# A change to a kernel

A Trainium2 kernel in raw Bass. Each change is traced through the code before it is run; then its result is given, and at the end why.

## The inputs

From the reference program:

~~~python
D_MODEL = 2048
BATCH = 1
SEQ = 512
DEPTH = 1
DEC_BATCH = 8
DEC_SEQ = 8
PAST_LEN = 4096
PAGE_SIZE = 128
D_SSM = D_MODEL // 2
SSM_GROUP_CH = 16
SSM_GROUPS = D_SSM // SSM_GROUP_CH
SSM_STATE = 64
DT_MIN = 1e-3
DT_MAX = 1e-1
D_CONV = D_MODEL // 2
CONV_WIDTH = 3
N_IN = 2 * D_SSM + 4 * D_CONV + 2 * D_MODEL
SPLIT_POINTS = (D_SSM, 2 * D_SSM, 2 * D_SSM + D_CONV, 2 * D_SSM + 2 * D_CONV,
                2 * D_SSM + 3 * D_CONV, 2 * D_SSM + 4 * D_CONV,
                2 * D_SSM + 4 * D_CONV + D_MODEL)
DN_ALPHA = (2 * DEPTH) ** 0.25
DN_BETA = (8 * DEPTH) ** -0.25
LN_EPS = 1e-5
kernel_name = 's5_shortconv_gated_hybrid_step'
_drawn_inputs = setup_inputs
def setup_inputs(seed: int = 0) -> dict:
    key = jax.random.key(seed)
    ks = jax.random.split(key, 24)
    f32 = jnp.float32
    nrm = lambda k, shape, s: jax.random.normal(k, shape, f32) * s
    G, P, GC = SSM_GROUPS, SSM_STATE, SSM_GROUP_CH
    x_prompt = nrm(ks[0], (BATCH, SEQ, D_MODEL), 1.0)
    x_sample = nrm(ks[1], (DEC_BATCH, DEC_SEQ, D_MODEL), 1.0)
    state_ssm_re = nrm(ks[2], (DEPTH, DEC_BATCH, G, P), 0.3)
    state_ssm_im = nrm(ks[3], (DEPTH, DEC_BATCH, G, P), 0.3)
    state_conv = nrm(ks[4], (DEPTH, DEC_BATCH, CONV_WIDTH - 1, D_CONV), 1.0)
    w_in = nrm(ks[5], (DEPTH, D_MODEL, N_IN), D_MODEL ** -0.5)
    ssm_a_re = -0.5 + nrm(ks[6], (DEPTH, G, P), 0.01)
    n_idx = jnp.arange(P, dtype=f32) * math.pi
    ssm_a_im = n_idx + nrm(ks[7], (DEPTH, G, P), 0.01)
    ssm_log_dt = jax.random.uniform(ks[8], (DEPTH, G), f32,
                                    math.log(DT_MIN), math.log(DT_MAX))
    ssm_b_re = nrm(ks[9], (DEPTH, G, P, GC), (2 * GC) ** -0.5)
    ssm_b_im = nrm(ks[10], (DEPTH, G, P, GC), (2 * GC) ** -0.5)
    ssm_c_re = nrm(ks[11], (DEPTH, G, GC, P), P ** -0.5)
    ssm_c_im = nrm(ks[12], (DEPTH, G, GC, P), P ** -0.5)
    ssm_d = nrm(ks[13], (DEPTH, D_SSM), 1.0)
    w_glu = nrm(ks[14], (DEPTH, D_SSM, D_SSM), D_SSM ** -0.5)
    w_out_a = nrm(ks[15], (DEPTH, D_SSM, D_MODEL), DN_BETA * D_SSM ** -0.5)
    conv_w = nrm(ks[16], (DEPTH, CONV_WIDTH, D_CONV), CONV_WIDTH ** -0.5)
    w_out_c = nrm(ks[17], (DEPTH, D_CONV, D_MODEL), DN_BETA * D_CONV ** -0.5)
    w_o = nrm(ks[18], (DEPTH, D_MODEL, D_MODEL), DN_BETA * D_MODEL ** -0.5)
    ln_g = 1.0 + nrm(ks[19], (DEPTH, D_MODEL), 0.01)
    ln_b = nrm(ks[20], (DEPTH, D_MODEL), 0.01)
    return {'x_prompt': x_prompt, 'x_sample': x_sample,
            'state_ssm_re': state_ssm_re, 'state_ssm_im': state_ssm_im,
            'state_conv': state_conv, 'w_in': w_in,
            'ssm_a_re': ssm_a_re, 'ssm_a_im': ssm_a_im, 'ssm_log_dt': ssm_log_dt,
            'ssm_b_re': ssm_b_re, 'ssm_b_im': ssm_b_im,
            'ssm_c_re': ssm_c_re, 'ssm_c_im': ssm_c_im, 'ssm_d': ssm_d,
            'w_glu': w_glu, 'w_out_a': w_out_a, 'conv_w': conv_w,
            'w_out_c': w_out_c, 'w_o': w_o, 'ln_g': ln_g, 'ln_b': ln_b}
def setup_inputs(seed=0):
    import zlib
    import numpy as np
    out = dict(_drawn_inputs(seed))
    spreads = {}
    factors = {'ssm_a_re': 4.312,
     'ssm_c_re': 5.743,
     'ssm_c_im': 5.844,
     'w_glu': 4.853,
     'ln_g': 5.808,
     'ln_b': 5.738}
    for name, (base, spread) in spreads.items():
        noise = np.random.default_rng([zlib.crc32(name.encode()), seed]).standard_normal(out[name].shape)
        drawn = base * np.exp(spread * noise) if base else spread * noise
        out[name] = __import__('jax').numpy.asarray(drawn.astype(out[name].dtype))
    for name, factor in factors.items():
        out[name] = (out[name] * factor).astype(out[name].dtype)
    return out
~~~

## The kernel

This version passes the check below. Parts that the changes do not touch are left out, as marked.

~~~python
import numpy as np
import concourse.bass as bass
import concourse.mybir as mybir
from concourse.alu_op_type import AluOpType as ALU
F32 = mybir.dt.float32
F32R = mybir.dt.float32r
I32 = mybir.dt.int32
ACT = mybir.ActivationFunctionType
P = 128
D_MODEL = 2048
D_SSM = 1024
D_CONV = 1024
SEQ = 512
DEC_B = 8
DEC_T = 8
TOK = SEQ + DEC_B * DEC_T
TH = TOK // 2
KH = 8
KX = D_MODEL // P
NB = D_SSM // P
PAIRS = 32
STATE = 64
GC = 16
FINE = 16
COARSE = SEQ // FINE
SCAN_ENDS = 1 + DEC_B
ALPHA = float(2.0 ** 0.25)
LN_EPS = 1e-5
GELU_C = 0.044715
GELU_S = 2.0 * float(np.sqrt(2.0 / np.pi))
ROT_P = 2 * FINE + 2 * COARSE
C0 = 4 * 2 * 32
H0 = 4 * 2 * DEC_B
HOST_W = C0 + H0 + 1
CONV_W = 3 + 2 * DEC_B
QPAD = SEQ + 2 + DEC_B * (DEC_T + 2)
SETUP = PAIRS + NB * STATE
H_U = 0
H_CONV = H_U + 2 * NB
H_OUTC = H_CONV + 8 * NB
H_GLU = H_OUTC + 3 * KX
H_OUTA = H_GLU + 3 * NB
H_O = H_OUTA + 3 * KX
HALVES = H_O + 2 * KX
S_CONV = NB
S_OUTC = S_CONV + 4 * NB
S_GLU = S_OUTC + 2 * KX
S_OUTA = S_GLU + 2 * NB
S_O = S_OUTA + 2 * KX
POOL_BLOCKS = list(range(2, KX - 1, 3))
DVE_BLOCKS = [n for n in range(KX) if n not in POOL_BLOCKS]
MAGIC = 12582912.0
LOG2E = 1.4426950408889634
LN2_HI = 0.693359375
LN2_LO = -2.12194440e-4
TWO_PI = 2.0 * np.pi
PI_A = 6.28125
PI_B = float(np.float32(np.round((TWO_PI - PI_A) * 2.0 ** 20) / 2.0 ** 20))
PI_C = float(TWO_PI - PI_A - PI_B)
PI_LESS = 3.1415925
U_STORES = 16 * 5
B_STORES = 16 * 4 * NB
CONV_BU, CONV_C = (2, 5, 8, 11), (9, 15)
OUTC_BU, OUTC_C = (2, 4, 6, 8), (8, 11)
CONV_KEEP = (5, 8, 11, 14)
OUTC_KEEP = (5, 7, 9, 11)
class Steps:
    def __init__(self, sem, start=0):
        self.sem, self.base, self.k = sem, start, 0
    def at(self, base):
        self.base, self.k = base, 0
    def mark(self, ins):
        ins.then_inc(self.sem, 1)
        self.k += 1
    def value(self):
        return self.base + self.k
def build(nc, d):
    sb = lambda name, shape, dt=F32: nc.alloc_sbuf_tensor(name, shape, dt)
    sem = nc.alloc_semaphore
# ... lines 80 to 85 left out
    mask2 = sb("mask2", [P, 2])
    scan_mask = sb("scan_mask", [P, TOK])
    ones = sb("ones", [P, P])
# ... lines 89 to 94 left out
        def __init__(self, at):
            self.at = at
# ... lines 97 to 111 left out
    bb = r("bb", [P, NB, 2, STATE])
    bb_hi = r("bb_hi", [P, NB, 2, 2, STATE], F32R)
    bb_lo = r("bb_lo", [P, NB, 2, 2, STATE], F32R)
# ... lines 115 to 117 left out
    rot_all = r("rot_all", [P, PAIRS * ROT_P])
    mag_all = r("mag_all", [P, PAIRS])
    after_setup = r.at
    par3 = r("par3", [P, 3, SETUP])
    b_par = r("b_par", [P, 2, NB * STATE])
    s_dt, s_mag, s_x, s_k, s_f, s_p, s_c, s_s = (r(f"set{i}", [P, SETUP]) for i in range(8))
    s_i = r("s_i", [P, SETUP], I32)
    setup_end = r.at
    r = Region(after_setup)
    table1 = r("table1", [P, 2, TOK])
    bu = [r(f"bu{i}", [P, 2, TOK]) for i in range(2)]
# ... lines 129 to 147 left out
    host_blk = r("host_blk", [P, HOST_W])
# ... lines 149 to 171 left out
    acc = nc.alloc_psum_tensor("acc", [P, 2, 2, 512], F32)
    bu_ps = nc.alloc_psum_tensor("bu_ps", [P, 2, 512], F32)
    y_ps = nc.alloc_psum_tensor("y_ps", [P, 2, 512], F32)
    def halves_of(ps):
        return ps[:, :, 0:TH]
    def two(ap):
        return ap.rearrange("p (t n) -> p t n", t=2)
    u_dram = nc.dram_tensor("u_dram", [NB, P, TOK], F32, kind="Internal").ap()
    u_parts = nc.dram_tensor("u_parts", [NB, 4, 4, 32, TOK], F32, kind="Internal").ap()
    b_parts = nc.dram_tensor("b_parts", [NB, 4, 4, 32, 2 * P], F32, kind="Internal").ap()
    y_dram = nc.dram_tensor("y_dram", [NB, P, TOK], F32, kind="Internal").ap()
    part_dram = nc.dram_tensor("part_dram", [KX, P, TOK], F32, kind="Internal").ap()
    raw_loaded = [sem(f"raw_loaded{i}") for i in range(4)]
    hi_ready = sem("hi_ready")
    lo_ready = sem("lo_ready")
    half_done = sem("half_done")
# ... lines 188 to 191 left out
    par_loaded = sem("par_loaded")
    const_loaded = sem("const_loaded")
    dve_step = sem("dve_step")
    sin_in = sem("sin_in")
    sin_out = sem("sin_out")
    rot_ready = sem("rot_ready")
    u_evac = sem("u_evac")
    u_hi_ready = sem("u_hi_ready")
    u_lo_ready = sem("u_lo_ready")
    bb_ready = sem("bb_ready")
    bb_hi_ready = sem("bb_hi_ready")
    bb_lo_ready = sem("bb_lo_ready")
    b_stored = sem("b_stored")
# ... lines 205 to 262 left out
    ones_ready = sem("ones_ready")
    conv_last = sem("conv_last")
    def load_half(sp, h, slot, first=False):
        src = d["w"][h]
        if not first:
            v = sp.snap(h - 3) if not isinstance(h, int) else h - 3
            sp.wait_ge(lo_ready, v)
        sp.dma_start(w_raw[:, slot, :], src).then_inc(raw_loaded[slot], 16)
    block = nc.Block()
    blk = block.__enter__()
    @blk.sync
    def _(sp):
        for k in range(4):
            sp.dma_start(x_raw[:, k, :], d["xT"][k]).then_inc(x_loaded[k], 16)
            if k == 0:
                load_half(sp, 0, 0, True)
        for k in range(1, 4):
            sp.dma_start(x_raw[:, 4 * k:4 * k + 4, :],
                         d["xT"][4 * k:4 * k + 4].rearrange("k p n -> p k n")).then_inc(x_loaded[3 + k], 16)
            load_half(sp, k, k, True)
        sp.dma_start(par3[:, :, :], d["par3"]).then_inc(par_loaded, 16)
        sp.dma_start(b_par[:, :, :], d["b_par"]).then_inc(par_loaded, 16)
        sp.dma_start(conv_par[:, :, :], d["conv_par"]).then_inc(const_loaded, 16)
        sp.dma_start(mask2[:, :], d["mask2"]).then_inc(const_loaded, 16)
        sp.dma_start(scan_mask[:, :], d["scan_mask"]).then_inc(const_loaded, 16)
        sp.dma_start(ln_par[:, :, :], d["ln_par"]).then_inc(const_loaded, 16)
        def phase_u(i, last):
            for l in range(4):
                load_half(sp, i * 4 + (H_U + l + 4), l)
                if l >= 2:
                    s = l - 2
                    dst = u_dram[i * 2 + s]
                    v = sp.snap(i * 2 + (s + 1)) if not last else i * 2 + s + 1
                    sp.wait_ge(u_evac, v)
                    sp.dma_start(dst, u_stage[s][:, :]).then_inc(u_stored[s], 16)
                    parts = [u_parts[i * 2 + s, :, part] for part in range(4)]
                    sp.wait_ge(u_hi_ready, v)
                    sp.dma_start(parts[0], u_hi[s][:, :].bitcast(F32)).then_inc(u_stored[s], 16)
                    sp.dma_start(parts[2], u_hi[s][:, :].bitcast(F32)).then_inc(u_stored[s], 16)
                    sp.wait_ge(u_lo_ready, v)
                    sp.dma_start(parts[1], u_lo[s][:, :].bitcast(F32)).then_inc(u_stored[s], 16)
                    sp.dma_start(parts[3], u_lo[s][:, :].bitcast(F32)).then_inc(u_stored[s], 16)
        with sp.Fori(0, NB // 2 - 1) as i:
            phase_u(i, False)
        def load_block(b):
            a = (d["host_blk"][b], u_dram[b])
            v = sp.snap(b + 1) if not isinstance(b, int) else b + 1
            sp.wait_ge(y_read, v)
            for dst, src in zip((host_blk[:, :], u_blk[:, :]), a):
                sp.dma_start(dst, src).then_inc(blk_loaded, 16)
        def store_y(b):
            dst = y_dram[b]
            v = sp.snap(b + 1) if not isinstance(b, int) else b + 1
            sp.wait_ge(y_made, v)
            sp.dma_start(dst, y_pre[:, :]).then_inc(y_stored, 16)
        def load_pair(b, j):
            a = (u_parts[b, j].rearrange("q r n -> (q r) n"), b_parts[b, j].rearrange("q r n -> (q r) n"))
            if isinstance(b, int):
                if b * 4 + j >= 2:
                    sp.wait_ge(bu_done, (b * 4 + j) * 2 - 2)
            else:
                sp.wait_ge(bu_done, sp.snap(b * 8 + (2 * j - 2)))
            for dst, src in zip((u_pair[j % 2][:, :], b_pair[j % 2][:, :]), a):
                sp.dma_start(dst.bitcast(F32), src).then_inc(pair_loaded[j % 2], 16)
        sp.wait_ge(u_stored[0], U_STORES)
        load_block(0)
        phase_u(NB // 2 - 1, True)
        sp.wait_ge(const_loaded, 64)
        for part in range(4):
            src, ready = ((bb_hi, bb_hi_ready), (bb_lo, bb_lo_ready))[part // 2]
            sp.wait_ge(ready, 2)
            for b in range(NB):
                sp.dma_start(b_parts[b, :, part], src[:, b].rearrange("p c g n -> p (c g n)").bitcast(F32))\
                  .then_inc(b_stored, 16)
        sp.wait_ge(b_stored, B_STORES)
        load_pair(0, 0)
        load_pair(0, 1)
        for s in range(2):
            sp.wait_ge(u_stored[s], U_STORES * NB // 2)
        with sp.Fori(0, 4) as i:
            for l in range(16):
                load_half(sp, i * 16 + (H_CONV + l + 4), l % 4)
                if l - 1 in CONV_BU:
                    j = CONV_BU.index(l - 1) + 2
                    load_pair(i + j // 4, j % 4)
            load_block(i + 1)
            store_y(i)
        def phase_outc(i, last):
# ... lines 351 to 443 left out
        def x_there(k):
            pe.wait_ge(xl_ready, k + 1)
        def phase_u(i, head):
            for l in range(4):
                if l < 2 and not head:
                    fresh(l, i)
                half(i * 4 + (H_U + l), l, l % 2, xh, xl, (l // 2) * KH, l < 2, l >= 2,
                     per_block=x_there if head and l % 2 == 0 else None)
# ... lines 452 to 536 left out
        def merged_there(k):
            pe.wait_ge(xl_ready, KX + k + 1)
# ... lines 539 to 561 left out
    def _(act):
        act.sem_inc(bu_evac, 1)
        act.sem_inc(h_kept, 2)
        def split(h, slot, n, first=False):
            if first:
                act.wait_ge(raw_loaded[slot], 16)
            else:
                act.wait_ge(raw_loaded[slot], n * 16)
            if not (isinstance(h, int) and h < 2):
                act.wait_ge(half_done, h - 1)
            act.activation(w_hi[slot % 2][:, :], w_raw[:, slot, :], ACT.Copy).then_inc(hi_ready, 1)
        def split_next(i, per, h0, l):
            n = h0 + l + 1
            split(i * per + n, n % 4, i * (per // 4) + (n // 4 + 1))
        def evac_sig(dst, h, par, ready, free=True):
            act.wait_ge(half_done, h + 1)
            ins = act.activation(two(dst), halves_of(acc[:, par]), ACT.Sigmoid)
            ins.then_inc(ready, 1)
        def x_high(k):
            act.wait_ge(x_loaded[k if k < 4 else 3 + k // 4], 16)
            act.activation(xh[:, k, :], x_raw[:, k, :], ACT.Copy).then_inc(xh_ready, 1)
        x_high(0)
        split(0, 0, 1, True)
        for k in range(1, KH):
            x_high(k)
        def phase_u(i, head, sines=False):
            for l in range(4):
                split_next(i, 4, H_U, l)
                if head and l < 2:
                    for k in range(4):
                        x_high(KH + 4 * l + k)
                if sines and l == 1:
                    act.wait_ge(sin_in, 1)
                    act.activation(s_s[:, :], s_x[:, :], ACT.Sin).then_inc(sin_out, 1)
                    act.activation(s_c[:, :], s_x[:, :], ACT.Sin, scale=0.5).then_inc(sin_out, 1)
                if l >= 2:
                    s = l - 2
                    act.wait_ge(half_done, i * 4 + (l + 1))
                    if head:
                        act.wait_ge(xl_ready, KX)
                    else:
                        act.wait_ge(u_stored[s], i * U_STORES)
                    act.activation(two(u_stage[s][:, :]), halves_of(acc[:, s]), ACT.Copy)\
                       .then_inc(u_evac, 1)
                    act.wait_ge(u_evac, i * 2 + (s + 1))
                    act.sem_inc(acc_free[s], 1)
                    act.activation(u_hi[s][:, :], u_stage[s][:, :], ACT.Copy).then_inc(u_hi_ready, 1)
        phase_u(0, True)
        phase_u(1, False, True)
        with act.Fori(2, NB // 2) as i:
            phase_u(i, False)
        act.wait_ge(const_loaded, 64)
        act.wait_ge(bb_ready, 2)
        for g in range(2):
            act.activation(bb_hi[:, :, :, g, :], bb[:, :, :, :], ACT.Copy, scale=mask2[:, g:g + 1])\
               .then_inc(bb_hi_ready, 1)
        def decay(p, j, b):
            act.wait_ge(table_free, p + 1)
            act.activation(rmask[j % 2][:, :], scan_mask[:, :], ACT.Copy,
                           scale=mag_blk[:, j:j + 1]).then_inc(rmask_ready, 1)
        def evac_bu(p, j, c):
            act.wait_ge(bu_done, p * 2 + (c + 1))
            if c == 0:
                act.wait_ge(h_ready, p * 2 + 1)
            act.activation(two(bu[j % 2][:, c, :]), halves_of(bu_ps), ACT.Copy).then_inc(bu_evac, 1)
        def keep_states(p, j):
            act.wait_ge(h_ready, p * 2 + 5)
# ... lines 629 to 631 left out
        def keep_conv(cb):
            act.wait_ge(q_read, cb + 2)
            act.activation(last_conv[:, cb, 0, :], q_pad[:, SEQ:SEQ + 2], ACT.Copy).then_inc(conv_last, 1)
            qs = q_pad[:, SEQ + 2:QPAD].rearrange("p (b t) -> p b t", b=DEC_B)
            act.activation(last_conv[:, cb, 1:, :], qs[:, :, DEC_T:], ACT.Copy).then_inc(conv_last, 1)
# ... lines 637 to 783 left out
    def _(dve):
        own = Steps(dve_step)
        def link(ins):
            own.mark(ins)
            dve.wait_ge(dve_step, own.value())
        def mark(ins):
            own.mark(ins)
        def split(h, slot):
            dve.wait_ge(hi_ready, h + 1)
            dve.tensor_tensor(w_lo[slot % 2][:, :], w_raw[:, slot, :], w_hi[slot % 2][:, :].bitcast(F32),
                              ALU.subtract).then_inc(lo_ready, 1)
        def split_next(i, per, h0, l):
            n = h0 + l + 1
            split(i * per + n, n % 4)
# ... lines 798 to 804 left out
        def x_low(k):
            dve.wait_ge(xh_ready, k + 1)
            dve.tensor_tensor(xl[:, k, :], x_raw[:, k, :], xh[:, k, :].bitcast(F32), ALU.subtract)\
               .then_inc(xl_ready, 1)
        x_low(0)
        split(0, 0)
        for k in range(1, KH):
            x_low(k)
        A_RE, A_IM, LOG_DT = par3[:, 0, :], par3[:, 1, :], par3[:, 2, :]
        def exp_reduce(x):
            link(dve.tensor_scalar(s_k[:, :], x, LOG2E, None, ALU.mult))
            link(dve.tensor_scalar(s_k[:, :], s_k[:, :], MAGIC, None, ALU.add))
            link(dve.tensor_scalar(s_k[:, :], s_k[:, :], MAGIC, None, ALU.subtract))
            link(dve.scalar_tensor_tensor(s_f[:, :], s_k[:, :], -LN2_HI, x, ALU.mult, ALU.add))
            link(dve.scalar_tensor_tensor(s_f[:, :], s_k[:, :], -LN2_LO, s_f[:, :], ALU.mult, ALU.add))
        def exp_series():
            link(dve.tensor_scalar(s_p[:, :], s_f[:, :], 1.0 / 5040, None, ALU.mult))
            for n in (720, 120, 24, 6, 2, 1):
                link(dve.scalar_tensor_tensor(s_p[:, :], s_p[:, :], 1.0 / n, s_f[:, :], ALU.add, ALU.mult))
        def exp_scale(out):
            link(dve.tensor_scalar(s_k[:, :], s_k[:, :], 127.0, None, ALU.add))
            link(dve.tensor_scalar(s_k[:, :], s_k[:, :], 0.0, 255.0, ALU.max, ALU.min))
            link(dve.tensor_copy(s_i[:, :], s_k[:, :]))
            link(dve.tensor_scalar(s_i[:, :], s_i[:, :], 23, None, ALU.logical_shift_left))
            link(dve.scalar_tensor_tensor(out, s_p[:, :], 1.0, s_i[:, :].bitcast(F32), ALU.add, ALU.mult))
        def angles():
            link(dve.tensor_tensor(s_x[:, :], A_IM, s_dt[:, :], ALU.mult))
            link(dve.tensor_scalar(s_k[:, :], s_x[:, :], 1.0 / TWO_PI, None, ALU.mult))
            link(dve.tensor_scalar(s_k[:, :], s_k[:, :], MAGIC, None, ALU.add))
            link(dve.tensor_scalar(s_k[:, :], s_k[:, :], MAGIC, None, ALU.subtract))
            for part in (PI_A, PI_B, PI_C):
                link(dve.scalar_tensor_tensor(s_x[:, :], s_k[:, :], -part, s_x[:, :], ALU.mult, ALU.add))
            dve.tensor_scalar(s_x[:, :], s_x[:, :], -PI_LESS, PI_LESS, ALU.max, ALU.min).then_inc(sin_in, 1)
        def phase_and_lam():
            dve.wait_ge(sin_out, 2)
            link(dve.tensor_tensor(s_c[:, :], s_c[:, :], s_c[:, :], ALU.mult))
            link(dve.tensor_scalar(s_c[:, :], s_c[:, :], -2.0, 1.0, ALU.mult, ALU.add))
            st = slice(0, PAIRS)
            link(dve.tensor_tensor(s_f[:, st], s_c[:, st], s_c[:, st], ALU.mult))
            link(dve.tensor_tensor(s_p[:, st], s_s[:, st], s_s[:, st], ALU.mult))
            link(dve.tensor_tensor(s_f[:, st], s_f[:, st], s_p[:, st], ALU.add))
            link(dve.tensor_scalar(s_f[:, st], s_f[:, st], -0.5, 1.5, ALU.mult, ALU.add))
            link(dve.tensor_tensor(fine(0, 0, 1), s_c[:, st].rearrange("p (b j) -> p b j", j=4).unsqueeze(3),
                                   s_f[:, st].rearrange("p (b j) -> p b j", j=4).unsqueeze(3), ALU.mult))
            link(dve.tensor_tensor(fine(1, 0, 1), s_s[:, st].rearrange("p (b j) -> p b j", j=4).unsqueeze(3),
                                   s_f[:, st].rearrange("p (b j) -> p b j", j=4).unsqueeze(3), ALU.mult))
            link(dve.tensor_copy(mag_all[:, :], s_mag[:, st]))
        rot = rot_all[:, :].rearrange("p (b j w) -> p b j w", j=4, w=ROT_P)
        def fine(c, a, b):
            return rot[:, :, :, c * FINE + a:c * FINE + b]
        def coarse(c, a, b):
            return rot[:, :, :, 2 * FINE + c * COARSE + a:2 * FINE + c * COARSE + b]
        def tmp(t, n):
            return t[:, 0:PAIRS * n].rearrange("p (b j n) -> p b j n", j=4, n=n)
        def turn(out, a, by, n):
            e = lambda x: x.to_broadcast([P, NB, 4, n])
            link(dve.tensor_tensor(tmp(s_f, n), a[0], e(by[0]), ALU.mult))
            link(dve.tensor_tensor(tmp(s_p, n), a[1], e(by[1]), ALU.mult))
            link(dve.tensor_tensor(tmp(s_x, n), a[0], e(by[1]), ALU.mult))
            link(dve.tensor_tensor(tmp(s_k, n), a[1], e(by[0]), ALU.mult))
            link(dve.tensor_tensor(out[0], tmp(s_f, n), tmp(s_p, n), ALU.subtract))
            link(dve.tensor_tensor(out[1], tmp(s_x, n), tmp(s_k, n), ALU.add))
        def fine_table(n):
            turn([fine(c, n, 2 * n) for c in (0, 1)], [fine(c, 0, n) for c in (0, 1)],
                 [fine(c, n - 1, n) for c in (0, 1)], n)
        def coarse_start():
            link(dve.memset(coarse(0, 0, 1), 1.0))
            link(dve.memset(coarse(1, 0, 1), 0.0))
            for c in range(2):
                link(dve.tensor_copy(coarse(c, 1, 2), fine(c, FINE - 1, FINE)))
        def coarse_table(n):
            turn([coarse(c, n, n + 1) for c in (0, 1)], [coarse(c, n - 1, n) for c in (0, 1)],
                 [coarse(c, 1, 2) for c in (0, 1)], 1)
            turn([coarse(c, n + 1, 2 * n) for c in (0, 1)], [coarse(c, 1, n) for c in (0, 1)],
                 [coarse(c, n, n + 1) for c in (0, 1)], n - 1)
        ch = slice(PAIRS, SETUP)
        a_re, a_im = A_RE[:, ch], A_IM[:, ch]
        q_re, q_im, w0, w1 = s_s[:, ch], s_c[:, ch], s_mag[:, ch], s_dt[:, ch]
        def zoh_lam():
            link(dve.tensor_tensor(w1, s_mag[:, ch], s_s[:, ch], ALU.mult))
            link(dve.tensor_tensor(w0, s_mag[:, ch], s_c[:, ch], ALU.mult))
            link(dve.tensor_scalar(w0, w0, 1.0, None, ALU.subtract))
            link(dve.tensor_tensor(s_f[:, ch], a_re, a_re, ALU.mult))
            link(dve.tensor_tensor(s_p[:, ch], a_im, a_im, ALU.mult))
            link(dve.tensor_tensor(s_f[:, ch], s_f[:, ch], s_p[:, ch], ALU.add))
            link(dve.reciprocal(s_f[:, ch], s_f[:, ch]))
        def zoh_q():
            link(dve.tensor_tensor(q_re, w0, a_re, ALU.mult))
            link(dve.tensor_tensor(s_p[:, ch], w1, a_im, ALU.mult))
            link(dve.tensor_tensor(q_re, q_re, s_p[:, ch], ALU.add))
            link(dve.tensor_tensor(q_re, q_re, s_f[:, ch], ALU.mult))
            link(dve.tensor_tensor(q_im, w1, a_re, ALU.mult))
            link(dve.tensor_tensor(s_p[:, ch], w0, a_im, ALU.mult))
            link(dve.tensor_tensor(q_im, q_im, s_p[:, ch], ALU.subtract))
            link(dve.tensor_tensor(q_im, q_im, s_f[:, ch], ALU.mult))
        def zoh_b():
            blocks = lambda x: x.rearrange("p (b s) -> p b s", b=NB)
            for c, (qa, qb, op) in enumerate(((q_re, q_im, ALU.subtract), (q_im, q_re, ALU.add))):
                link(dve.tensor_tensor(w0, qa, b_par[:, 0, :], ALU.mult))
                link(dve.tensor_tensor(w1, qb, b_par[:, 1, :], ALU.mult))
                dve.tensor_tensor(bb[:, :, c, :], blocks(w0), blocks(w1), op).then_inc(bb_ready, 1)
                dve.wait_ge(bb_ready, c + 1)
        for h in range(2 * NB):
            split(h + 1, (h + 1) % 4)
            if h >= 2 and h % 4 >= 2:
                s, n = h % 2, h // 4 * 2 + h % 2
# ... lines 911 to 916 left out
                for k in range(4):
                    x_low(KH + 4 * h + k)
            if h == 2:
                dve.wait_ge(par_loaded, 32)
                exp_reduce(LOG_DT)
            if h == 3:
                exp_series()
                exp_scale(s_dt[:, :])
            if h == 4:
                angles()
                link(dve.tensor_tensor(s_dt[:, :], A_RE, s_dt[:, :], ALU.mult))
            if h == 5:
                exp_reduce(s_dt[:, :])
                exp_series()
            if h == 6:
                exp_scale(s_mag[:, :])
                phase_and_lam()
            if h == 7:
                for n in (1, 2, 4):
                    fine_table(n)
            if h == 8:
                fine_table(8)
                coarse_start()
                for n in (2, 3):
                    turn([coarse(c, n, n + 1) for c in (0, 1)], [coarse(c, n - 1, n) for c in (0, 1)],
                         [coarse(c, 1, 2) for c in (0, 1)], 1)
            if h == 9:
                coarse_table(4)
                coarse_table(8)
            if h == 10:
                coarse_table(16)
                dve.sem_inc(rot_ready, 1)
            if h == 11:
                zoh_lam()
            if h == 12:
                zoh_q()
            if h == 13:
                zoh_b()
                dve.memset(ones[:, :], 1.0).then_inc(ones_ready, 1)
        dve.wait_ge(const_loaded, 64)
        for g in range(2):
            dve.wait_ge(bb_hi_ready, g + 1)
            dve.scalar_tensor_tensor(bb_lo[:, :, :, g, :], bb[:, :, :, :], mask2[:, g:g + 1],
                                     bb_hi[:, :, :, g, :].bitcast(F32), ALU.mult, ALU.subtract)\
               .then_inc(bb_lo_ready, 1)
        q_prompt = q_pad[:, 0:SEQ + 2]
        q_sample = q_pad[:, SEQ + 2:QPAD].rearrange("p (b t) -> p b t", b=DEC_B)
        def spread(t, n):
            return t.unsqueeze(1).to_broadcast([P, 2, n])
# ... lines 966 to 1013 left out
        def free(par):
            dve.sem_inc(acc_free[par], 1)
# ... lines 1016 to 1057 left out
        STEPS_CONV = own.value()
# ... lines 1059 to 1082 left out
        CONV_STEPS = 41
# ... lines 1084 to 1087 left out
        STEPS_OUTC = STEPS_CONV + 4 * CONV_STEPS
        OUTC_STEPS = 14
# ... lines 1090 to 1116 left out
        STEPS_GLU = own.value()
# ... lines 1118 to 1144 left out
        STEPS_OUTA = own.value()
# ... lines 1146 to 1170 left out
        STEPS_O = STEPS_OUTA + KX
# ... lines 1172 to 1230 left out
    def _(pool):
        pool.sem_inc(h_ready, 3)
        pool.sem_inc(h_used, 2)
        def make_table(p, s):
            pool.wait_ge(table_free, p + 1)
            at = p * ROT_P
            f = lambda c: rot_all[:, bass.ds(at + c * FINE, FINE)].unsqueeze(1).to_broadcast([P, COARSE, FINE])
            g = lambda c: rot_all[:, bass.ds(at + (2 * FINE + c * COARSE), COARSE)]\
                .unsqueeze(2).to_broadcast([P, COARSE, FINE])
            grid = lambda x: x.rearrange("p (a b) -> p a b", b=FINE)
            for c, (ga, gb) in enumerate(((0, 1), (1, 0))):
                pool_step.mark(pool.tensor_tensor(grid(table[s][:, c, 0:SEQ]), g(ga), f(0), ALU.mult))
                pool_step.mark(pool.tensor_tensor(grid(t_tmp[:, c, :]), g(gb), f(1), ALU.mult))
                sample = rot_all[:, bass.ds(at + c * FINE, DEC_T)].unsqueeze(1).to_broadcast([P, DEC_B, DEC_T])
                pool_step.mark(pool.tensor_copy(
                    table[s][:, c, SEQ:].rearrange("p (b t) -> p b t", b=DEC_B), sample))
            pool.wait_ge(pool_step.sem, pool_step.value())
            for c, op in enumerate((ALU.subtract, ALU.add)):
                out = table[s][:, c, 0:SEQ]
                pool.tensor_tensor(out, out, t_tmp[:, c, :], op).then_inc(table_ready, 1)
        pool_step = Steps(sem("pool_step"))
        def add_frame(p, j):
            s = j % 2
            pool.wait_ge(prod1_ready, p * 2 + 2)
            pool.tensor_tensor(bu[s][:, 0, :], m1[:, 0, :], m2[:, 1, :], ALU.add).then_inc(v_ready, 1)
            pool.tensor_tensor(bu[s][:, 1, :], m1[:, 1, :], m2[:, 0, :], ALU.subtract).then_inc(v_ready, 1)
        def add_back(p, j):
            s = j % 2
            pool.wait_ge(prod2_ready, p * 2 + 2)
            pool.wait_ge(h_used, p + 1)
            pool.wait_ge(h_kept, p + 1)
            pool.tensor_tensor(hst[s][:, 0, :], bu[s][:, 0, :], m2[:, 1, :], ALU.subtract).then_inc(h_ready, 1)
            pool.tensor_tensor(hst[s][:, 1, :], bu[s][:, 1, :], m2[:, 0, :], ALU.add).then_inc(h_ready, 1)
        def block(p0, k0, last):
            pool_step.at(k0)
            for j in range(4):
                add_frame(p0 + j, j)
                if j < 3:
                    make_table(p0 + (j + 1), (j + 1) % 2)
                add_back(p0 + j, j)
            if not last:
                make_table(p0 + 4, 0)
        pool.wait_ge(rot_ready, 1)
        make_table(0, 0)
        per = 6 * 4
        with pool.Fori(0, NB - 1) as b:
            block(b * 4, b * per + 6, False)
            assert pool_step.k == per
        block((NB - 1) * 4, (NB - 1) * per + 6, True)
        pool.wait_ge(rstd_ready, 1)
        pool_step.at((NB - 1) * per + 6 + 18)
        for n in POOL_BLOCKS:
            pool_step.mark(pool.tensor_tensor(r_all[:, n, :], r_all[:, n, :], rstd[:, :], ALU.mult))
            pool.wait_ge(pool_step.sem, pool_step.value())
            pool.tensor_tensor(r_all[:, n, :], r_all[:, n, :], mean_r[:, :], ALU.subtract).then_inc(norm_pool, 1)
    block.__exit__(None, None, None)
def kernel(x_prompt, x_sample, state_ssm_re, state_ssm_im, state_conv, w_in, ssm_a_re, ssm_a_im,
# ... lines 1288 to 1293 left out
    xT = np.ascontiguousarray(tokens.T).reshape(KX, P, TOK)
# ... lines 1295 to 1302 left out
    def side_by_side(v):
        return [v[n + o][k:k + 1] for n in range(0, len(v), 2) for k in range(2) for o in range(2)]
# ... lines 1305 to 1314 left out
    w = np.concatenate(order, 0)
    def two_layouts(a):
        states = a.reshape(PAIRS, 2 * STATE).T
        channels = np.broadcast_to(a.reshape(NB, 8, 1, STATE), (NB, 8, GC, STATE))
        channels = channels.transpose(1, 2, 0, 3).reshape(P, NB * STATE)
        return np.concatenate([states, channels], 1)
    log_dt = np.broadcast_to(f(ssm_log_dt)[0][:, None], (2 * PAIRS, STATE))
    par3 = np.stack([two_layouts(a) for a in (f(ssm_a_re)[0], f(ssm_a_im)[0], log_dt)], 1)
    def channel_rows(a):
        return a.reshape(NB, 8, STATE, GC).transpose(1, 3, 0, 2).reshape(P, NB * STATE)
    b_par = np.stack([channel_rows(f(ssm_b_re)[0]), channel_rows(f(ssm_b_im)[0])], 1)
    host_blk = np.zeros((NB, P, HOST_W), np.float32)
    cv = host_blk[:, :, 0:C0].reshape(NB, 2, STATE, 4, 2, 2, GC)
    cv = np.zeros((NB, 2, STATE, 4, 2, 2, GC), np.float32)
    for part, src in enumerate((ssm_c_re, ssm_c_im)):
# ... lines 1330 to 1341 left out
    mask2 = (np.arange(P)[:, None] // GC % 2 == np.arange(2)[None]).astype(np.float32)
    starts = np.ones(TOK, np.float32)
    starts[0] = 0
    starts[SEQ::DEC_T] = 0
    scan_mask = np.broadcast_to(starts, (P, TOK))
    arrays = {"w": w, "xT": xT, "par3": par3, "b_par": b_par, "host_blk": host_blk,
              "conv_par": conv_par, "ln_par": ln_par, "mask2": mask2, "scan_mask": scan_mask}
    nc = bacc.Bacc("TRN2", target_bir_lowering=False, num_devices=1, dynamic_dma_scratch_size=1024)
    d, feed = {}, {}
    for name, a in arrays.items():
        a = np.ascontiguousarray(a)
        feed[f"in_{name}"] = a
        d[name] = nc.dram_tensor(f"in_{name}", a.shape, F32, kind="ExternalInput").ap()
    for name, shape in (("outT", [KX, P, TOK]), ("out_state", [P, PAIRS, 2, SCAN_ENDS]),
                        ("out_conv", [P, NB, SCAN_ENDS, 2])):
        d[name] = nc.dram_tensor(name, shape, F32, kind="ExternalOutput").ap()
# ... lines 1358 to 1368 left out
~~~

## The check

Each version is built for the chip and then run in the instruction-level simulator with its race detector on. The run must end, and the outputs must be finite and agree with the reference within bounds. A version can fail by a data race, a semaphore race, a deadlock, NaN or inf, wrong values, a read of memory that it has not written, or a refusal by the build. The simulator fills memory that was never written with NaN and refuses most reads of bytes that still belong to an earlier tile.

## Change 1, to the kernel above

~~~diff
--- before.py
+++ after.py
@@ -118,10 +118,12 @@
     rot_all = r("rot_all", [P, PAIRS * ROT_P])
     mag_all = r("mag_all", [P, PAIRS])
     after_setup = r.at
-    par3 = r("par3", [P, 3, SETUP])
+    a_par = r("a_par", [P, 2, SETUP])
+    log_dt = r("log_dt", [P, PAIRS + NB])
     b_par = r("b_par", [P, 2, NB * STATE])
     s_dt, s_mag, s_x, s_k, s_f, s_p, s_c, s_s = (r(f"set{i}", [P, SETUP]) for i in range(8))
     s_i = r("s_i", [P, SETUP], I32)
+    turn_t = [r(f"turn_t{i}", [P, PAIRS * FINE]) for i in range(2)]
     setup_end = r.at
     r = Region(after_setup)
     table1 = r("table1", [P, 2, TOK])
@@ -181,6 +183,11 @@
     b_parts = nc.dram_tensor("b_parts", [NB, 4, 4, 32, 2 * P], F32, kind="Internal").ap()
     y_dram = nc.dram_tensor("y_dram", [NB, P, TOK], F32, kind="Internal").ap()
     part_dram = nc.dram_tensor("part_dram", [KX, P, TOK], F32, kind="Internal").ap()
+    rot = rot_all[:, :].rearrange("p (b j w) -> p b j w", j=4, w=ROT_P)
+    def fine(c, a, b):
+        return rot[:, :, :, c * FINE + a:c * FINE + b]
+    def coarse(c, a, b):
+        return rot[:, :, :, 2 * FINE + c * COARSE + a:2 * FINE + c * COARSE + b]
     raw_loaded = [sem(f"raw_loaded{i}") for i in range(4)]
     hi_ready = sem("hi_ready")
     lo_ready = sem("lo_ready")
@@ -194,7 +201,7 @@
     dve_step = sem("dve_step")
     sin_in = sem("sin_in")
     sin_out = sem("sin_out")
-    rot_ready = sem("rot_ready")
+    phase_ready = sem("phase_ready")
     u_evac = sem("u_evac")
     u_hi_ready = sem("u_hi_ready")
     u_lo_ready = sem("u_lo_ready")
@@ -280,7 +287,8 @@
             sp.dma_start(x_raw[:, 4 * k:4 * k + 4, :],
                          d["xT"][4 * k:4 * k + 4].rearrange("k p n -> p k n")).then_inc(x_loaded[3 + k], 16)
             load_half(sp, k, k, True)
-        sp.dma_start(par3[:, :, :], d["par3"]).then_inc(par_loaded, 16)
+        sp.dma_start(log_dt[:, :], d["log_dt"]).then_inc(par_loaded, 16)
+        sp.dma_start(a_par[:, :, :], d["a_par"]).then_inc(par_loaded, 16)
         sp.dma_start(b_par[:, :, :], d["b_par"]).then_inc(par_loaded, 16)
         sp.dma_start(conv_par[:, :, :], d["conv_par"]).then_inc(const_loaded, 16)
         sp.dma_start(mask2[:, :], d["mask2"]).then_inc(const_loaded, 16)
@@ -331,12 +339,16 @@
         for part in range(4):
             src, ready = ((bb_hi, bb_hi_ready), (bb_lo, bb_lo_ready))[part // 2]
             sp.wait_ge(ready, 2)
-            for b in range(NB):
+            sp.dma_start(b_parts[0, :, part], src[:, 0].rearrange("p c g n -> p (c g n)").bitcast(F32))\
+              .then_inc(b_stored, 16)
+        sp.wait_ge(b_stored, 16 * 4)
+        load_pair(0, 0)
+        load_pair(0, 1)
+        for part in range(4):
+            src = (bb_hi, bb_lo)[part // 2]
+            for b in range(1, NB):
                 sp.dma_start(b_parts[b, :, part], src[:, b].rearrange("p c g n -> p (c g n)").bitcast(F32))\
                   .then_inc(b_stored, 16)
-        sp.wait_ge(b_stored, B_STORES)
-        load_pair(0, 0)
-        load_pair(0, 1)
         for s in range(2):
             sp.wait_ge(u_stored[s], U_STORES * NB // 2)
         with sp.Fori(0, 4) as i:
@@ -344,6 +356,8 @@
                 load_half(sp, i * 16 + (H_CONV + l + 4), l % 4)
                 if l - 1 in CONV_BU:
                     j = CONV_BU.index(l - 1) + 2
+                    if j == 4:
+                        sp.wait_ge(b_stored, B_STORES)
                     load_pair(i + j // 4, j % 4)
             load_block(i + 1)
             store_y(i)
@@ -584,7 +598,7 @@
         split(0, 0, 1, True)
         for k in range(1, KH):
             x_high(k)
-        def phase_u(i, head, sines=False):
+        def phase_u(i, head, sines=False, b_high=False):
             for l in range(4):
                 split_next(i, 4, H_U, l)
                 if head and l < 2:
@@ -594,6 +608,12 @@
                     act.wait_ge(sin_in, 1)
                     act.activation(s_s[:, :], s_x[:, :], ACT.Sin).then_inc(sin_out, 1)
                     act.activation(s_c[:, :], s_x[:, :], ACT.Sin, scale=0.5).then_inc(sin_out, 1)
+                if b_high and l == 1:
+                    act.wait_ge(const_loaded, 64)
+                    act.wait_ge(bb_ready, 2)
+                    for g in range(2):
+                        act.activation(bb_hi[:, :, :, g, :], bb[:, :, :, :], ACT.Copy,
+                                       scale=mask2[:, g:g + 1]).then_inc(bb_hi_ready, 1)
                 if l >= 2:
                     s = l - 2
                     act.wait_ge(half_done, i * 4 + (l + 1))
@@ -608,13 +628,8 @@
                     act.activation(u_hi[s][:, :], u_stage[s][:, :], ACT.Copy).then_inc(u_hi_ready, 1)
         phase_u(0, True)
         phase_u(1, False, True)
-        with act.Fori(2, NB // 2) as i:
-            phase_u(i, False)
-        act.wait_ge(const_loaded, 64)
-        act.wait_ge(bb_ready, 2)
-        for g in range(2):
-            act.activation(bb_hi[:, :, :, g, :], bb[:, :, :, :], ACT.Copy, scale=mask2[:, g:g + 1])\
-               .then_inc(bb_hi_ready, 1)
+        phase_u(2, False)
+        phase_u(3, False, b_high=True)
         def decay(p, j, b):
             act.wait_ge(table_free, p + 1)
             act.activation(rmask[j % 2][:, :], scan_mask[:, :], ACT.Copy,
@@ -810,23 +825,27 @@
         split(0, 0)
         for k in range(1, KH):
             x_low(k)
-        A_RE, A_IM, LOG_DT = par3[:, 0, :], par3[:, 1, :], par3[:, 2, :]
-        def exp_reduce(x):
-            link(dve.tensor_scalar(s_k[:, :], x, LOG2E, None, ALU.mult))
-            link(dve.tensor_scalar(s_k[:, :], s_k[:, :], MAGIC, None, ALU.add))
-            link(dve.tensor_scalar(s_k[:, :], s_k[:, :], MAGIC, None, ALU.subtract))
-            link(dve.scalar_tensor_tensor(s_f[:, :], s_k[:, :], -LN2_HI, x, ALU.mult, ALU.add))
-            link(dve.scalar_tensor_tensor(s_f[:, :], s_k[:, :], -LN2_LO, s_f[:, :], ALU.mult, ALU.add))
-        def exp_series():
-            link(dve.tensor_scalar(s_p[:, :], s_f[:, :], 1.0 / 5040, None, ALU.mult))
-            for n in (720, 120, 24, 6, 2, 1):
-                link(dve.scalar_tensor_tensor(s_p[:, :], s_p[:, :], 1.0 / n, s_f[:, :], ALU.add, ALU.mult))
-        def exp_scale(out):
-            link(dve.tensor_scalar(s_k[:, :], s_k[:, :], 127.0, None, ALU.add))
-            link(dve.tensor_scalar(s_k[:, :], s_k[:, :], 0.0, 255.0, ALU.max, ALU.min))
-            link(dve.tensor_copy(s_i[:, :], s_k[:, :]))
-            link(dve.tensor_scalar(s_i[:, :], s_i[:, :], 23, None, ALU.logical_shift_left))
-            link(dve.scalar_tensor_tensor(out, s_p[:, :], 1.0, s_i[:, :].bitcast(F32), ALU.add, ALU.mult))
+        A_RE, A_IM = a_par[:, 0, :], a_par[:, 1, :]
+        def exp_reduce(x, n):
+            link(dve.tensor_scalar(s_k[:, 0:n], x, LOG2E, None, ALU.mult))
+            link(dve.tensor_scalar(s_k[:, 0:n], s_k[:, 0:n], MAGIC, None, ALU.add))
+            link(dve.tensor_scalar(s_k[:, 0:n], s_k[:, 0:n], MAGIC, None, ALU.subtract))
+            link(dve.scalar_tensor_tensor(s_f[:, 0:n], s_k[:, 0:n], -LN2_HI, x, ALU.mult, ALU.add))
+            link(dve.scalar_tensor_tensor(s_f[:, 0:n], s_k[:, 0:n], -LN2_LO, s_f[:, 0:n], ALU.mult, ALU.add))
+        def exp_series(n):
+            link(dve.tensor_scalar(s_p[:, 0:n], s_f[:, 0:n], 1.0 / 5040, None, ALU.mult))
+            for m in (720, 120, 24, 6, 2, 1):
+                link(dve.scalar_tensor_tensor(s_p[:, 0:n], s_p[:, 0:n], 1.0 / m, s_f[:, 0:n], ALU.add, ALU.mult))
+        def exp_scale(out, n):
+            link(dve.tensor_scalar(s_k[:, 0:n], s_k[:, 0:n], 127.0, None, ALU.add))
+            link(dve.tensor_scalar(s_k[:, 0:n], s_k[:, 0:n], 0.0, 255.0, ALU.max, ALU.min))
+            link(dve.tensor_copy(s_i[:, 0:n], s_k[:, 0:n]))
+            link(dve.tensor_scalar(s_i[:, 0:n], s_i[:, 0:n], 23, None, ALU.logical_shift_left))
+            link(dve.scalar_tensor_tensor(out, s_p[:, 0:n], 1.0, s_i[:, 0:n].bitcast(F32), ALU.add, ALU.mult))
+        def spread_dt():
+            link(dve.tensor_copy(s_dt[:, 0:PAIRS], log_dt[:, 0:PAIRS]))
+            link(dve.tensor_copy(s_dt[:, PAIRS:].rearrange("p (b s) -> p b s", b=NB),
+                                 log_dt[:, PAIRS:].unsqueeze(2).to_broadcast([P, NB, STATE])))
         def angles():
             link(dve.tensor_tensor(s_x[:, :], A_IM, s_dt[:, :], ALU.mult))
             link(dve.tensor_scalar(s_k[:, :], s_x[:, :], 1.0 / TWO_PI, None, ALU.mult))
@@ -848,35 +867,8 @@
                                    s_f[:, st].rearrange("p (b j) -> p b j", j=4).unsqueeze(3), ALU.mult))
             link(dve.tensor_tensor(fine(1, 0, 1), s_s[:, st].rearrange("p (b j) -> p b j", j=4).unsqueeze(3),
                                    s_f[:, st].rearrange("p (b j) -> p b j", j=4).unsqueeze(3), ALU.mult))
+            dve.sem_inc(phase_ready, 1)
             link(dve.tensor_copy(mag_all[:, :], s_mag[:, st]))
-        rot = rot_all[:, :].rearrange("p (b j w) -> p b j w", j=4, w=ROT_P)
-        def fine(c, a, b):
-            return rot[:, :, :, c * FINE + a:c * FINE + b]
-        def coarse(c, a, b):
-            return rot[:, :, :, 2 * FINE + c * COARSE + a:2 * FINE + c * COARSE + b]
-        def tmp(t, n):
-            return t[:, 0:PAIRS * n].rearrange("p (b j n) -> p b j n", j=4, n=n)
-        def turn(out, a, by, n):
-            e = lambda x: x.to_broadcast([P, NB, 4, n])
-            link(dve.tensor_tensor(tmp(s_f, n), a[0], e(by[0]), ALU.mult))
-            link(dve.tensor_tensor(tmp(s_p, n), a[1], e(by[1]), ALU.mult))
-            link(dve.tensor_tensor(tmp(s_x, n), a[0], e(by[1]), ALU.mult))
-            link(dve.tensor_tensor(tmp(s_k, n), a[1], e(by[0]), ALU.mult))
-            link(dve.tensor_tensor(out[0], tmp(s_f, n), tmp(s_p, n), ALU.subtract))
-            link(dve.tensor_tensor(out[1], tmp(s_x, n), tmp(s_k, n), ALU.add))
-        def fine_table(n):
-            turn([fine(c, n, 2 * n) for c in (0, 1)], [fine(c, 0, n) for c in (0, 1)],
-                 [fine(c, n - 1, n) for c in (0, 1)], n)
-        def coarse_start():
-            link(dve.memset(coarse(0, 0, 1), 1.0))
-            link(dve.memset(coarse(1, 0, 1), 0.0))
-            for c in range(2):
-                link(dve.tensor_copy(coarse(c, 1, 2), fine(c, FINE - 1, FINE)))
-        def coarse_table(n):
-            turn([coarse(c, n, n + 1) for c in (0, 1)], [coarse(c, n - 1, n) for c in (0, 1)],
-                 [coarse(c, 1, 2) for c in (0, 1)], 1)
-            turn([coarse(c, n + 1, 2 * n) for c in (0, 1)], [coarse(c, 1, n) for c in (0, 1)],
-                 [coarse(c, n, n + 1) for c in (0, 1)], n - 1)
         ch = slice(PAIRS, SETUP)
         a_re, a_im = A_RE[:, ch], A_IM[:, ch]
         q_re, q_im, w0, w1 = s_s[:, ch], s_c[:, ch], s_mag[:, ch], s_dt[:, ch]
@@ -887,16 +879,13 @@
             link(dve.tensor_tensor(s_f[:, ch], a_re, a_re, ALU.mult))
             link(dve.tensor_tensor(s_p[:, ch], a_im, a_im, ALU.mult))
             link(dve.tensor_tensor(s_f[:, ch], s_f[:, ch], s_p[:, ch], ALU.add))
+        def zoh_abs():
             link(dve.reciprocal(s_f[:, ch], s_f[:, ch]))
-        def zoh_q():
-            link(dve.tensor_tensor(q_re, w0, a_re, ALU.mult))
-            link(dve.tensor_tensor(s_p[:, ch], w1, a_im, ALU.mult))
-            link(dve.tensor_tensor(q_re, q_re, s_p[:, ch], ALU.add))
-            link(dve.tensor_tensor(q_re, q_re, s_f[:, ch], ALU.mult))
-            link(dve.tensor_tensor(q_im, w1, a_re, ALU.mult))
-            link(dve.tensor_tensor(s_p[:, ch], w0, a_im, ALU.mult))
-            link(dve.tensor_tensor(q_im, q_im, s_p[:, ch], ALU.subtract))
-            link(dve.tensor_tensor(q_im, q_im, s_f[:, ch], ALU.mult))
+        def zoh_q(q, x, y, op):
+            link(dve.tensor_tensor(q, x, a_re, ALU.mult))
+            link(dve.tensor_tensor(s_p[:, ch], y, a_im, ALU.mult))
+            link(dve.tensor_tensor(q, q, s_p[:, ch], op))
+            link(dve.tensor_tensor(q, q, s_f[:, ch], ALU.mult))
         def zoh_b():
             blocks = lambda x: x.rearrange("p (b s) -> p b s", b=NB)
             for c, (qa, qb, op) in enumerate(((q_re, q_im, ALU.subtract), (q_im, q_re, ALU.add))):
@@ -904,6 +893,13 @@
                 link(dve.tensor_tensor(w1, qb, b_par[:, 1, :], ALU.mult))
                 dve.tensor_tensor(bb[:, :, c, :], blocks(w0), blocks(w1), op).then_inc(bb_ready, 1)
                 dve.wait_ge(bb_ready, c + 1)
+        def bb_low():
+            dve.wait_ge(const_loaded, 64)
+            for g in range(2):
+                dve.wait_ge(bb_hi_ready, g + 1)
+                dve.scalar_tensor_tensor(bb_lo[:, :, :, g, :], bb[:, :, :, :], mask2[:, g:g + 1],
+                                         bb_hi[:, :, :, g, :].bitcast(F32), ALU.mult, ALU.subtract)\
+                   .then_inc(bb_lo_ready, 1)
         for h in range(2 * NB):
             split(h + 1, (h + 1) % 4)
             if h >= 2 and h % 4 >= 2:
@@ -917,48 +913,36 @@
                 for k in range(4):
                     x_low(KH + 4 * h + k)
             if h == 2:
-                dve.wait_ge(par_loaded, 32)
-                exp_reduce(LOG_DT)
+                dve.wait_ge(par_loaded, 48)
+                n = PAIRS + NB
+                exp_reduce(log_dt[:, :], n)
+                exp_series(n)
+                exp_scale(log_dt[:, :], n)
+                spread_dt()
             if h == 3:
-                exp_series()
-                exp_scale(s_dt[:, :])
+                angles()
             if h == 4:
-                angles()
                 link(dve.tensor_tensor(s_dt[:, :], A_RE, s_dt[:, :], ALU.mult))
+                exp_reduce(s_dt[:, :], SETUP)
             if h == 5:
-                exp_reduce(s_dt[:, :])
-                exp_series()
+                exp_series(SETUP)
             if h == 6:
-                exp_scale(s_mag[:, :])
+                exp_scale(s_mag[:, :], SETUP)
+            if h == 7:
                 phase_and_lam()
-            if h == 7:
-                for n in (1, 2, 4):
-                    fine_table(n)
             if h == 8:
-                fine_table(8)
-                coarse_start()
-                for n in (2, 3):
-                    turn([coarse(c, n, n + 1) for c in (0, 1)], [coarse(c, n - 1, n) for c in (0, 1)],
-                         [coarse(c, 1, 2) for c in (0, 1)], 1)
+                zoh_lam()
             if h == 9:
-                coarse_table(4)
-                coarse_table(8)
+                zoh_abs()
             if h == 10:
-                coarse_table(16)
-                dve.sem_inc(rot_ready, 1)
+                zoh_q(q_re, w0, w1, ALU.add)
             if h == 11:
-                zoh_lam()
+                zoh_q(q_im, w1, w0, ALU.subtract)
             if h == 12:
-                zoh_q()
+                zoh_b()
             if h == 13:
-                zoh_b()
-                dve.memset(ones[:, :], 1.0).then_inc(ones_ready, 1)
-        dve.wait_ge(const_loaded, 64)
-        for g in range(2):
-            dve.wait_ge(bb_hi_ready, g + 1)
-            dve.scalar_tensor_tensor(bb_lo[:, :, :, g, :], bb[:, :, :, :], mask2[:, g:g + 1],
-                                     bb_hi[:, :, :, g, :].bitcast(F32), ALU.mult, ALU.subtract)\
-               .then_inc(bb_lo_ready, 1)
+                bb_low()
+        dve.memset(ones[:, :], 1.0).then_inc(ones_ready, 1)
         q_prompt = q_pad[:, 0:SEQ + 2]
         q_sample = q_pad[:, SEQ + 2:QPAD].rearrange("p (b t) -> p b t", b=DEC_B)
         def spread(t, n):
@@ -1249,6 +1233,32 @@
                 out = table[s][:, c, 0:SEQ]
                 pool.tensor_tensor(out, out, t_tmp[:, c, :], op).then_inc(table_ready, 1)
         pool_step = Steps(sem("pool_step"))
+        def step(ins):
+            pool_step.mark(ins)
+            pool.wait_ge(pool_step.sem, pool_step.value())
+        def tmp(t, n):
+            return t[:, 0:PAIRS * n].rearrange("p (b j n) -> p b j n", j=4, n=n)
+        def turn(out, a, by, n):
+            e = lambda x: x.to_broadcast([P, NB, 4, n])
+            step(pool.tensor_tensor(tmp(turn_t[0], n), a[0], e(by[0]), ALU.mult))
+            step(pool.tensor_tensor(tmp(turn_t[1], n), a[1], e(by[1]), ALU.mult))
+            step(pool.tensor_tensor(tmp(s_x, n), a[0], e(by[1]), ALU.mult))
+            step(pool.tensor_tensor(tmp(s_k, n), a[1], e(by[0]), ALU.mult))
+            step(pool.tensor_tensor(out[0], tmp(turn_t[0], n), tmp(turn_t[1], n), ALU.subtract))
+            step(pool.tensor_tensor(out[1], tmp(s_x, n), tmp(s_k, n), ALU.add))
+        def fine_table(n):
+            turn([fine(c, n, 2 * n) for c in (0, 1)], [fine(c, 0, n) for c in (0, 1)],
+                 [fine(c, n - 1, n) for c in (0, 1)], n)
+        def coarse_start():
+            step(pool.memset(coarse(0, 0, 1), 1.0))
+            step(pool.memset(coarse(1, 0, 1), 0.0))
+            for c in range(2):
+                step(pool.tensor_copy(coarse(c, 1, 2), fine(c, FINE - 1, FINE)))
+        def coarse_table(n):
+            turn([coarse(c, n, n + 1) for c in (0, 1)], [coarse(c, n - 1, n) for c in (0, 1)],
+                 [coarse(c, 1, 2) for c in (0, 1)], 1)
+            turn([coarse(c, n + 1, 2 * n) for c in (0, 1)], [coarse(c, 1, n) for c in (0, 1)],
+                 [coarse(c, n, n + 1) for c in (0, 1)], n - 1)
         def add_frame(p, j):
             s = j % 2
             pool.wait_ge(prod1_ready, p * 2 + 2)
@@ -1270,15 +1280,24 @@
                 add_back(p0 + j, j)
             if not last:
                 make_table(p0 + 4, 0)
-        pool.wait_ge(rot_ready, 1)
+        pool.wait_ge(phase_ready, 1)
+        for n in (1, 2, 4, 8):
+            fine_table(n)
+        coarse_start()
+        for n in (2, 3):
+            turn([coarse(c, n, n + 1) for c in (0, 1)], [coarse(c, n - 1, n) for c in (0, 1)],
+                 [coarse(c, 1, 2) for c in (0, 1)], 1)
+        for n in (4, 8, 16):
+            coarse_table(n)
         make_table(0, 0)
         per = 6 * 4
+        tables_start = pool_step.value()
         with pool.Fori(0, NB - 1) as b:
-            block(b * 4, b * per + 6, False)
+            block(b * 4, b * per + tables_start, False)
             assert pool_step.k == per
-        block((NB - 1) * 4, (NB - 1) * per + 6, True)
+        block((NB - 1) * 4, (NB - 1) * per + tables_start, True)
         pool.wait_ge(rstd_ready, 1)
-        pool_step.at((NB - 1) * per + 6 + 18)
+        pool_step.at((NB - 1) * per + tables_start + 18)
         for n in POOL_BLOCKS:
             pool_step.mark(pool.tensor_tensor(r_all[:, n, :], r_all[:, n, :], rstd[:, :], ALU.mult))
             pool.wait_ge(pool_step.sem, pool_step.value())
@@ -1318,8 +1337,10 @@
         channels = np.broadcast_to(a.reshape(NB, 8, 1, STATE), (NB, 8, GC, STATE))
         channels = channels.transpose(1, 2, 0, 3).reshape(P, NB * STATE)
         return np.concatenate([states, channels], 1)
-    log_dt = np.broadcast_to(f(ssm_log_dt)[0][:, None], (2 * PAIRS, STATE))
-    par3 = np.stack([two_layouts(a) for a in (f(ssm_a_re)[0], f(ssm_a_im)[0], log_dt)], 1)
+    a_par = np.stack([two_layouts(f(a)[0]) for a in (ssm_a_re, ssm_a_im)], 1)
+    log_dt = f(ssm_log_dt)[0]
+    log_dt = np.concatenate([np.repeat(log_dt.reshape(PAIRS, 2), STATE, 1).T,
+                             np.repeat(log_dt.reshape(NB, 8), GC, 1).T], 1)
     def channel_rows(a):
         return a.reshape(NB, 8, STATE, GC).transpose(1, 3, 0, 2).reshape(P, NB * STATE)
     b_par = np.stack([channel_rows(f(ssm_b_re)[0]), channel_rows(f(ssm_b_im)[0])], 1)
@@ -1344,7 +1365,7 @@
     starts[0] = 0
     starts[SEQ::DEC_T] = 0
     scan_mask = np.broadcast_to(starts, (P, TOK))
-    arrays = {"w": w, "xT": xT, "par3": par3, "b_par": b_par, "host_blk": host_blk,
+    arrays = {"w": w, "xT": xT, "a_par": a_par, "log_dt": log_dt, "b_par": b_par, "host_blk": host_blk,
               "conv_par": conv_par, "ln_par": ln_par, "mask2": mask2, "scan_mask": scan_mask}
     nc = bacc.Bacc("TRN2", target_bir_lowering=False, num_devices=1, dynamic_dma_scratch_size=1024)
     d, feed = {}, {}
~~~

### Trace

1. The hunks, in the diff's order.
- SBUF: `par3` becomes `a_par` and `log_dt`; `turn_t[0..1]` is added before `setup_end`.
- `rot`, `fine`, `coarse` move to build level.
- `rot_ready` becomes `phase_ready`.
- Sync: three parameter DMAs on `par_loaded`; block 0 of `b_parts` is stored first, pairs 0 and 1 are loaded, then blocks 1 to 7 are stored; a `b_stored` wait is added at `j == 4`.
- ACT: the `phase_u` loop is unrolled; `bb_hi` is made in phase 3 at `l == 1`.
- DVE: exp over n columns, `spread_dt`, the signal, the rotation tables removed, `zoh_*` split and rescheduled, `bb_low` at h = 13, the `ones` memset after the loop.
- Pool: takes the rotation tables, using `turn_t`, `s_x`, `s_k`; step bases shift.
- Host: new `a_par` and `log_dt` arrays.

2. Sizes. SETUP = 32 + 512 = 544. `par3` took 1632 floats; `a_par` 1088, `log_dt` 40 and `turn_t` 1024 make 2152, so 2080 bytes more per partition. The total cannot be formed, since the remaining regions are left out. `setup_end` follows the new tensors. Its use is left out.

3. Is `log_dt` laid out correctly? `reshape(32, 2)` repeated 64 times on axis 1 and transposed gives [128, 32], with partition parity*64 + state, as in `two_layouts`. `reshape(8, 8)` repeated 16 gives [128, 8], with partition group*16 + channel. Concatenated, this is [128, 40] = `[P, PAIRS + NB]`. The channel part is broadcast by `unsqueeze(2).to_broadcast([P, NB, STATE])` into 8*64 columns. The values match.

4. Does DVE read parameters before they land? Three DMAs add 48, and `dve.wait_ge(par_loaded, 48)` needs all of them. The reassigned `n` at h = 2 comes after that trip's use in the u block, and `s, n` is set anew there; the series loop uses `m`.

5. DVE schedule. h = 2: `log_dt` becomes dt, then `s_dt`. h = 3: `angles` reads `s_dt`; its clip raises `sin_in`. h = 4: `s_dt` is scaled, and `exp_reduce` writes `s_k` and `s_f`. ACT meanwhile reads only `s_x` and writes `s_s` and `s_c`. h = 5 and 6 finish `s_mag`. h = 7: `phase_and_lam` waits `sin_out` 2, then overwrites `s_f` and `s_p`, already consumed by linked steps. h = 8 to 12 are the ZOH pieces. Before `zoh_lam` reuses the channel columns of `s_mag`, nothing else needs them; `mag_all` takes the state columns.

6. Does Pool start before its source exists? Both `fine(c, 0, 1)` writes are inside `link`, which waits `dve_step`, and only then `dve.sem_inc(phase_ready, 1)`. The `mag_all` copy comes after the signal, but no printed Pool line reads `mag_all`.

7. Do Pool and DVE share scratch now? Pool writes `turn_t`, `s_x`, `s_k`. DVE after the signal uses `s_mag`, `s_s`, `s_c`, `s_dt`, `s_f`, `s_p`, `b_par`, `a_par`: disjoint. ACT's reads of `s_x` end before `sin_out`, which precedes `phase_ready`. DVE's last use of `s_k` is in `exp_scale` at h = 6, linked.

8. Pool internals. The Trainium skill (GPSIMD reference) says consecutive Pool instructions do not order the Q7 cores; each new operation is followed by a semaphore wait through `step`, which covers that. The operands are SBUF, and memset, copy and elementwise operations are ones the engine has. `tmp` at n = 15 uses 480 of 512 floats.

9. Counts. Fine: 4 turns; (2, 3): 2 turns; `coarse_table` for 4, 8, 16: 6 turns. 12*6 + 4 = 76, plus 6 for `make_table(0, 0)` = 82. Block b = 0 begins at 82, b = 1 at 106, b = 7 at 250, and the end at 268 = 7*24 + 82 + 18. All agree with `tables_start`. For n = 4, entry 4 comes from 3 and 1, and 5..7 from 1..3 by 4: every source was written earlier.

10. Deadlock in phase 3? At h = 13 ACT issues split 14, then waits `bb_ready` 2. DVE reaches `zoh_b` at h = 12 after split 13, whose high part ACT made at l = 0. At h = 13 DVE's split 14 needs `hi_ready` 15, given before ACT's wait; `bb_low` then waits on `bb_hi_ready`, which ACT raises next. No cycle. `const_loaded` DMAs were issued before sync's loop. Unrolled i = 3, l = 3 gives h = 16, slot 0, count 5, as the loop expression gave.

11. `b_stored`: the wait for 64 has exactly four DMAs issued before it, so all four must be complete. 28 more follow, for 512. In trip i = 0, pairs 2 and 3 still read block 0; at `j == 4` the wait for 512 precedes the load of block 1. Trips 1 to 3 find it already met. `u_parts[0]` was covered by `u_stored[0]` at 80. The later stores read `bb_hi` and `bb_lo`, which lie below `after_setup` and are not reused by that region.

12. Does the reused setup space race with Pool's tables? With plain packing, `bu[1]` spans 9216..13824 and `s_x` starts at 12960, so ACT's pair 1 evacuation can land on Pool scratch. Its `h_ready >= 3` is met by `pool.sem_inc(h_ready, 3)` alone, so that wait gives no order. `table1` and `hst` are written by Pool itself, after its waited steps. For `bu[1]`, pair 1 belongs to l = 5 in `CONV_BU`, three halves after pair 0; an order could come through DVE's splits after it has used table 0, but `to_frame`, `conv_body` and `bu_part` are left out. Addresses of `rmask`, `u_pair` and `b_pair` are left out too. The question stays open, without a printed failure.

13. `ones` and its signal merely move later on DVE. Its PE readers use `ones_ready`.

14. Weighing. Counts, values, signals and waits agree on the printed lines. The riskiest new access is Pool's `s_x`/`s_k`/`turn_t` scratch. Against setup work, `dve.sem_inc(phase_ready, 1)` after the linked writes closes it; against later occupants of that space the closing lines are partly left out. A data race there is the main alternative, and lack of space a smaller one. The forecast is a pass.

Verdict before the run: it passes the check (chance of passing: 64 in 100).

### Result

The version passed the check.

## Why change 1 passed

A near version deadlocked:

~~~text
DeadlockException: Deadlock detected!
simulate(): machine quiescent with 45 timeline(s) still parked — deadlock:
  core 0 I-1554: parked on SemWait { wait: SyncWait { sync_type: semaphore, id: 105, ant_name: Some("lo_ready"), wait_mode: sem_ge_reg, wait_value: None, wait_reg: Some("PE_tmp_1551") }, receive_overhead_ns: 29 }
  core 0 I-1571: parke
~~~

From that version to this one:

~~~diff
--- before.py
+++ after.py
@@ -599,5 +599,5 @@
         for k in range(1, KH):
             x_high(k)
-        def phase_u(i, head, sines=False):
+        def phase_u(i, head, sines=False, b_high=False):
             for l in range(4):
                 split_next(i, 4, H_U, l)
@@ -609,4 +609,10 @@
                     act.activation(s_s[:, :], s_x[:, :], ACT.Sin).then_inc(sin_out, 1)
                     act.activation(s_c[:, :], s_x[:, :], ACT.Sin, scale=0.5).then_inc(sin_out, 1)
+                if b_high and l == 1:
+                    act.wait_ge(const_loaded, 64)
+                    act.wait_ge(bb_ready, 2)
+                    for g in range(2):
+                        act.activation(bb_hi[:, :, :, g, :], bb[:, :, :, :], ACT.Copy,
+                                       scale=mask2[:, g:g + 1]).then_inc(bb_hi_ready, 1)
                 if l >= 2:
                     s = l - 2
@@ -623,11 +629,6 @@
         phase_u(0, True)
         phase_u(1, False, True)
-        with act.Fori(2, NB // 2) as i:
-            phase_u(i, False)
-        act.wait_ge(const_loaded, 64)
-        act.wait_ge(bb_ready, 2)
-        for g in range(2):
-            act.activation(bb_hi[:, :, :, g, :], bb[:, :, :, :], ACT.Copy, scale=mask2[:, g:g + 1])\
-               .then_inc(bb_hi_ready, 1)
+        phase_u(2, False)
+        phase_u(3, False, b_high=True)
         def decay(p, j, b):
             act.wait_ge(table_free, p + 1)
~~~

The easiest break was the wait that DVE now makes inside its loop: at h = 13 it runs `split(14)` and then `bb_low()`, which waits `bb_hi_ready`. In this version ACT raises that in phase 3 at `l == 1`, after `split_next` has raised `hi_ready` to 15. ACT's own `act.wait_ge(bb_ready, 2)` is met by DVE's `zoh_b()` at h = 12, which needs only split 13, made by ACT at l = 0. So neither engine waits on something behind the other's wait.

The near version differs only on ACT: it made `bb_hi` after the whole `phase_u` loop. By the code, ACT at i = 3, l = 3 waits `half_done` 16. PE's half 15 needs `lo_ready` 16, by the order of the splits, since the lines of `half` are left out. DVE gives that in `split(15)` at h = 14, behind `bb_low()`, which waits for the `bb_hi_ready` that ACT has still to issue. The message shows a wait on `lo_ready` with register `PE_tmp_1551`; its value is not printed, but 16 fits the counts above.

The rule comes from the code: each engine runs its stream in order, so a wait must not sit ahead of the increment that its signaller needs. In the kernel before the change `bb_lo` was made after DVE's loop, which kept the late `bb_hi` safe.

The trace in hindsight. The forecast was right. Step 10 decided it: splits 13 and 14, `bb_ready` at h = 12, `bb_hi_ready` right after; it did not consider the other placement, after ACT's loop. The counts of step 9 (76, 82, 106, 250, 268) and step 11 (64, 28 stores, 512) recount.

Step 12 stayed open because `to_frame`, `conv_body`, `bu_part` and the remaining region addresses are left out. The clean run settles, for the simulator, that Pool's scratch meets no unordered access there. Step 2's space doubt is settled by the build. Step 13's "PE readers use `ones_ready`" rested on left-out lines. The chip is not run.

To carry over. When work moves into an engine's loop and waits on another engine, check that the other engine signals before its own next wait that depends, through any third engine, on later trips of the first loop.
